# A change to a kernel

A Trainium2 kernel in Tile. Each change is traced through the code before it is run; then its result is given, and at the end why.

## The inputs

From the reference program:

~~~python
D_MODEL = 1024
BATCH = 1
SEQ = 512
DEPTH = 2
N_MIXERS = 4
MIX_WIDTH = D_MODEL
GROUP_WIDTH = MIX_WIDTH // N_MIXERS
S5_WIDTH = GROUP_WIDTH
S5_GROUP_CH = 16
S5_GROUPS = S5_WIDTH // S5_GROUP_CH
S5_STATE = 64
CONV_WIDTH = GROUP_WIDTH
CONV_K = 31
MLA_HEADS = 4
MLA_V_DIM = GROUP_WIDTH // MLA_HEADS
MLA_NOPE_DIM = MLA_V_DIM
MLA_ROPE_DIM = MLA_NOPE_DIM // 2
MLA_Q_RANK = GROUP_WIDTH
MLA_KV_RANK = GROUP_WIDTH // 2
GQA_HEADS = 4
GQA_KV_HEADS = 2
GQA_HEAD_DIM = GROUP_WIDTH // GQA_HEADS
D_FF = ((8 * D_MODEL // 3 + 127) // 128) * 128
FFN_CONV_K = 3
GRID_W = 64
Q_BLOCK = 128
ROPE_THETA = 10000.0
NORM_EPS = 1e-6
IN_SIZES = (S5_WIDTH, 2 * CONV_WIDTH, MLA_Q_RANK, MLA_KV_RANK, MLA_ROPE_DIM,
            GQA_HEADS * GQA_HEAD_DIM, GQA_KV_HEADS * GQA_HEAD_DIM, GQA_KV_HEADS * GQA_HEAD_DIM)
IN_COLS = sum(IN_SIZES)
IN_SPLIT_POINTS = tuple(int(v) for v in np.cumsum(IN_SIZES)[:-1])
kernel_name = 'hymba_style_s5_conformer_mla_gqa_encoder'
~~~

The reference program's inputs, by name, type and shape:

~~~text
x: float32 [1, 512, 1024]
attn_norm_g: float32 [2, 1024]
w_in: float32 [2, 1024, 1696]
s5_lam_re: float32 [2, 2, 16, 64]
s5_lam_im: float32 [2, 2, 16, 64]
s5_log_step: float32 [2, 2, 16]
s5_b_re: float32 [2, 2, 16, 64, 16]
s5_b_im: float32 [2, 2, 16, 64, 16]
s5_c_re: float32 [2, 2, 16, 16, 64]
s5_c_im: float32 [2, 2, 16, 16, 64]
s5_d: float32 [2, 256]
s5_w_glu: float32 [2, 256, 256]
s5_b_glu: float32 [2, 256]
conv_dw_w: float32 [2, 31, 256]
conv_dw_b: float32 [2, 256]
conv_ln_g: float32 [2, 256]
conv_ln_b: float32 [2, 256]
mla_q_norm_g: float32 [2, 256]
mla_w_uq: float32 [2, 256, 384]
mla_kv_norm_g: float32 [2, 128]
mla_w_ukv: float32 [2, 128, 512]
gqa_q_norm_g: float32 [2, 64]
gqa_k_norm_g: float32 [2, 64]
mix_norm_g: float32 [2, 4, 256]
w_out: float32 [2, 1024, 1024]
ffn_norm_g: float32 [2, 1024]
ffn_w_up: float32 [2, 1024, 5632]
ffn_conv_w: float32 [2, 3, 5632]
ffn_conv_b: float32 [2, 5632]
ffn_w_down: float32 [2, 2816, 1024]
final_norm_g: float32 [1024]
~~~

## The kernel

This version passes the check below. Parts that the changes do not touch are left out, as marked.

~~~python
import math
from contextlib import ExitStack
import concourse.bass as bass
import concourse.tile as tile
from concourse import mybir
from concourse._compat import with_exitstack
F32 = mybir.dt.float32
F32R = mybir.dt.float32r
I32 = mybir.dt.int32
AF = mybir.ActivationFunctionType
ALU = mybir.AluOpType
AX = mybir.AxisListType
PSUM = bass.MemoryType.PSUM
DRAM = bass.MemoryType.DRAM
P = 128
D = 1024
S = 512
L = 2
KT = D // P
DFF = 2816
NPAIR = DFF // P
PARTS = (6, 6, 6, 4)
OUTP = ((3,), (0, 1, 2))
CAPS = (3, 4, 4)
ORDER = ("SGMCpsgmyc", "SGMCsgmyc")
FAST = False
KEEPP = False
XPE = False
PE_TAPS = (0, 0)
EXPO = 'V'
NATIVE = ()
EARLY = (1, 0)
POST = False
CONV_PE = ((False, False), (False, False))
NOISE = 0.0
SEED = 0
EPS = 1e-6
G = 16
NS = 8
NC_ = S // NS
CK = 31
VEC = {}
_off = 0
for _n, _w in (
    ("attn_g", 8), ("ffn_g", 8), ("s5_d", 2), ("glu_b", 2), ("dw_w", 2 * CK), ("dw_t", 64), ("dw_b", 2),
    ("ln_g", 2), ("ln_b", 2), ("qn_g", 2), ("kvn_g", 1), ("gq_g", 1), ("gk_g", 1),
    ("mix_g", 8), ("fc_w", 3 * 2 * NPAIR), ("fc_b", 2 * NPAIR),
):
    VEC[_n] = (_off, _w)
    _off += _w
VECW = _off
CST = {}
_off = 0
for _n, _w in (
    ("ident", P), ("ones", P), ("blk", P), ("perm_g", P), ("perm_m", P),
    ("cos_g", S), ("sin_g", S), ("cos_m", S), ("sin_m", S), ("cmask", 64),
):
    CST[_n] = (_off, _w)
    _off += _w
CSTW = _off
NSLOT = 51
NBIG = 18
SLOTW = S + 3
XW = S + 32
S5W = 3 * G + 4 * G * 16
def _window(ap, dims, offset):
    return bass.AP(tensor=ap.tensor, offset=ap.offset + offset, ap=dims)
class _Ap:
    def __init__(self, base, chain, proto):
        self.base, self.chain, self.proto = base, chain, proto
    @property
    def shape(self):
        return self.proto.shape
    def _do(self, name, *a, **k):
        return _Ap(self.base, self.chain + ((name, a, k),), getattr(self.proto, name)(*a, **k))
    def __getitem__(self, i):
        return self._do("__getitem__", i)
    def rearrange(self, *a, **k):
        return self._do("rearrange", *a, **k)
    def bitcast(self, d):
        return self._do("bitcast", d)
    def window(self, dims, offset):
        return _Ap(self.base, self.chain + (("window", (dims, offset), {}),), _window(self.proto, dims, offset))
    def unsqueeze(self, d):
        return self._do("unsqueeze", d)
    def to_broadcast(self, s):
        return self._do("to_broadcast", s)
    def real(self):
        r = self.base.ap
        for name, a, k in self.chain:
            r = _window(r, *a) if name == "window" else getattr(r, name)(*a, **k)
        return r
class _Buf:
    def __init__(self, space, shape, dtype, words, ap=None):
        self.space, self.shape, self.dtype, self.words, self.ap = space, shape, dtype, words, ap
        self.writer, self.readers, self.users, self.at, self.cap = None, [], 0, None, None
class _Op:
    __slots__ = ("idx", "alts", "outs", "ins", "deps", "succ", "ndep", "ready", "rank", "bias", "eng", "done", "t0", "bufs")
def _free(ap):
    n = 1
    for d in ap.shape[1:]:
        n *= d
    return n
class _Plan:
    SETS = {"Exp": "exp", "Ln": "ln", "Tanh": "exp", "Sigmoid": "sig", "Silu": "silu", "Gelu_apprx_tanh": "gelu",
            "Sin": "silu"}
    def __init__(self, tc, pool, slots, banks, proto):
        self.tc, self.nc, self.pool = tc, tc.nc, pool
        self.slots, self.banks, self.proto = slots, banks, proto
        self.ops = []
        self.V, self.A, self.T, self.X, self.G = (_Eng(self, e) for e in ("V", "A", "T", "X", "G"))
        self.bias = 0
        self.made = 0
    def buf(self, space, shape, dtype, cap=None):
        words = 1
        for d in shape[1:]:
            words *= d
        if space != "ps":
            space = "t" if words <= 64 else "s" if words <= SLOTW else "b"
        b = _Buf(space, list(shape), dtype, words)
        b.cap = cap
        base = self.banks[0] if space == "ps" else self.proto
        return _Ap(b, (), self._view(base[:, :].bitcast(dtype), b))
    def _view(self, base, b):
        ap = base[0:b.shape[0], 0:b.words]
        if len(b.shape) > 2:
            names = "abcdef"[:len(b.shape) - 1]
            ap = ap.rearrange(f"p ({' '.join(names)}) -> p {' '.join(names)}",
                              **{c: s for c, s in zip(names, b.shape[1:])})
        return ap
    def _make(self, b):
        if b.space == "ps":
            b.ap = self._view(self.banks[b.at[1]], b)
            return
        cls, j = b.at
        self.made += 1
        t = self.pool.tile([128, b.words], b.dtype, tag=f"{cls}{j}", name=f"v{self.made}_{cls}{j}")
        b.ap = self._view(t, b)
    def fixed(self, ap):
        b = _Buf("fixed", list(ap.shape), None, 0, ap)
        return _Ap(b, (), ap)
    def add(self, alts):
# ... lines 143 to 145 left out
        for fn, a, k in alts[0][2] if alts[0][1] == "group" else [alts[0][1:4]]:
            op.outs += [z.base for z in (a[0], k.get("accum_out")) if isinstance(z, _Ap)]
            op.ins += [z.base for z in list(a[1:]) + list(k.values()) if isinstance(z, _Ap)]
            if fn == "matmul" and not k.get("start", True):
                op.ins.append(a[0].base)
        op.outs, op.ins = list(dict.fromkeys(op.outs)), list(dict.fromkeys(op.ins))
        deps = set()
        for b in op.ins:
            if b.writer is not None:
                deps.add(b.writer)
        for b in op.outs:
            if b.writer is not None:
                deps.add(b.writer)
            deps.update(b.readers)
# ... lines 160 to 164 left out
        op.deps = deps
        op.bias = self.bias
        for b in dict.fromkeys(op.ins + op.outs):
            b.users += 1
        self.ops.append(op)
        return op
    def tiled(self, mms):
        d = max(_cost("T", *m)[4] for m in mms) + 53.0 * (len(mms) - 1)
        return self.add([("T", "group", mms, {}, d, 0.0, 0.0)])
    def after(self, op, ap):
        op.deps.add(ap.base.writer)
    def run(self):
        ops = self.ops
        for op in ops:
            op.succ = []
            op.bufs = [b for b in dict.fromkeys(op.outs + op.ins) if b.space != "fixed"]
        for op in ops:
            for d in sorted(op.deps, key=lambda z: z.idx):
                d.succ.append(op)
        for op in reversed(ops):
            c = min(al[4] + al[5] for al in op.alts)
            m = c
            for s in op.succ:
                if op.alts[0][0] == "T" and s.alts[0][0] == "T" and s.outs[0] is op.outs[0]:
                    m = max(m, s.rank)
                else:
                    m = max(m, s.rank + c + 200.0)
            op.rank = m
        prio = [op.rank - self.BETA * op.idx + op.bias for op in ops]
        self.limit = dict(self.slots, ps=len(self.banks))
        ref, home = list(range(len(ops))), self.settle()
        best, self.spans = None, []
        for i in range(self.PASSES):
            got = self.forward(prio, ref, home, self.spans[-1] if i else None)
            self.spans.append(got[0])
            if best is None or got[0] < best[0]:
                best = got
            prio = self.backward(got[2], got[3])
            ref, home = got[1], {b: at[0] for b, at in got[5]}
        self.span, self.order = best[0], [ops[i] for i in best[1]]
        for op in ops:
            op.done, op.t0, op.eng = best[2][op.idx], best[4][op.idx], best[3][op.idx]
        for b, at in best[5]:
            b.at = at
    def settle(self):
# ... lines 210 to 213 left out
        for op in self.ops:
            for b in op.bufs:
                if b not in home:
                    home[b] = "b" if b.space == "s" and not left["s"] else b.space
                    left[home[b]] -= 1
                    if left[home[b]] < 0:
                        raise RuntimeError("the buffers do not fit: " + home[b])
            for b in op.bufs:
                users[b] -= 1
                if not users[b]:
                    left[home[b]] += 1
        return home
    def backward(self, fin, eng):
# ... lines 227 to 235 left out
        for op in ops:
            if not left[op.idx]:
                heapq.heappush(events, (eng[op.idx][5], 1, op.idx))
        n = 0
        while n < len(ops):
            for e in free:
                if free[e] > now + 1e-6 or not wait[e]:
                    continue
                _, i = heapq.heappop(wait[e])
# ... lines 245 to 253 left out
                for d in ops[i].deps:
# ... lines 255 to 257 left out
                    left[j] -= 1
                    if not left[j]:
                        heapq.heappush(events, (ready[j] + eng[j][5], 1, j))
            if n == len(ops):
                break
            if not any(free[e] <= now + 1e-6 and wait[e] for e in free):
                now = max(now, events[0][0])
            while events and events[0][0] <= now + 1e-6:
                _, k, i = heapq.heappop(events)
                if k:
                    heapq.heappush(wait[eng[i][0]], (-fin[i], i))
        return tail
    def forward(self, prio, ref, home, horizon):
# ... lines 271 to 279 left out
        users, where, kind, first, last = {}, {}, dict(home), {}, {}
# ... lines 281 to 313 left out
        def room(c, k, a, z):
            return z <= a or int(load[c][a:z].max()) + k <= limit[c]
# ... lines 316 to 346 left out
        def put(op):
            flex = len(op.alts) > 1
            for al in op.alts:
                bisect.insort(cand["F" if flex and al[0] == "V" else al[0]], (-prio[op.idx], op.idx, op, al))
# ... lines 351 to 353 left out
        while len(order) < n:
            progress = False
            for e in free:
# ... lines 357 to 359 left out
                for l in (("V", "F") if e == "V" else (e,)):
                    tries = 0
                    for z in cand[l]:
                        k = -z[0]
                        if bk is not None and k <= bk:
                            break
                        if e == "A":
                            st = self.act_of(z[3])
                            if st is not None and st != act_set:
                                k -= self.SWITCH
                                if bk is not None and k <= bk:
                                    continue
                        if tries > self.TRIES and z[2] is not ops[ref[head]]:
                            continue
                        got = fits(z[2])
                        if got is not None:
                            best, bk, bg = z, k, got
                        else:
                            tries += 1
                    if best is not None:
                        break
                if best is None:
                    continue
                progress = True
                op, al = best[2:]
                for z in op.alts:
                    l = cand["F" if len(op.alts) > 1 and z[0] == "V" else z[0]]
                    del l[bisect.bisect_left(l, (best[0], best[1]))]
                for b, c in bg:
                    if c != kind[b]:
                        load[kind[b]][first[b]:last[b] + 1] -= 1
                        load[c][first[b]:last[b] + 1] += 1
                        kind[b] = c
                    where[b] = (c, space[c].pop(0))
                    load[c][head:first[b]] += 1
                    if b.cap:
                        load[b.cap[0]][head:first[b]] += 1
                        held[b.cap[0]] = held.get(b.cap[0], 0) + 1
                started[pos[op.idx]] = True
                while head < n and started[head]:
                    head += 1
                for b in op.bufs:
                    u = users[b]
                    while u and started[u[-1]]:
                        u.pop()
                    z = u[-1] if u else head - 1
                    if z < last[b]:
                        load[kind[b]][max(0, z + 1):last[b] + 1] -= 1
                        if b.cap:
                            load[b.cap[0]][max(0, z + 1):last[b] + 1] -= 1
                        last[b] = z
                dur = al[4]
                if e == "A":
                    st = self.act_of(al)
                    if st is not None and st != act_set:
                        dur += 1300.0
                        act_set = st
# ... lines 417 to 425 left out
            if progress:
                hold[0] = self.HOLD
                continue
            if not events:
                hold[0] = 1e9
                continue
            now = max(now, events[0][0])
            while events and events[0][0] <= now + 1e-6:
                _, k, _, op = heapq.heappop(events)
                if k == 2:
# ... lines 436 to 451 left out
    PASSES = 10
    LAT = {("A", "V"): 140.0, ("V", "V"): 127.0, ("T", "V"): 196.0, ("T", "A"): 197.0, ("V", "A"): 200.0,
           ("A", "T"): 260.0, ("V", "T"): 256.0, ("A", "A"): 110.0, ("T", "T"): 12.0}
    WINDOW = 400
    NEAR = {"s": 4, "b": 1, "t": 1, "ps": 1}
    KEEP = {"s": 10, "b": 3, "t": 4, "ps": 2}
    SWITCH = 3000.0
    BETA = 50.0
    TRIES = 5
    HOLD = 60000.0
    def act_of(self, al):
        f = al[3].get("func") if "func" in al[3] else (al[2][2] if al[1] == "activation" else None)
        return None if f is None else self.SETS.get(str(f).split(".")[-1])
    def emit(self):
        eng = {"V": self.nc.vector, "A": self.nc.scalar, "T": self.nc.tensor, "X": self.nc.sync, "G": self.nc.gpsimd}
        def res(z):
            return z.real() if isinstance(z, _Ap) else z
        with self.tc.manual_schedule():
            for op in self.order:
                for b in op.outs:
                    if b.ap is None:
                        self._make(b)
                e, fn, a, k = op.eng[:4]
                for fn, a, k in a if fn == "group" else [(fn, a, k)]:
                    self.issued(op, getattr(eng[e], fn)(*[res(z) for z in a], **{n: res(z) for n, z in k.items()}))
    def issued(self, op, inst):
        pass
class _Eng:
    def __init__(self, plan, e):
        self._p, self._e = plan, e
    def __getattr__(self, fn):
        def call(*a, **k):
            return self._p.add([_cost(self._e, fn, a, k)])
        return call
def _psum(z):
    return isinstance(z, _Ap) and z.base.space == "ps"
def _cost(e, fn, a, k):
    n = _free(a[0])
# ... lines 490 to 513 left out
    elif e == "A":
        d = (65.0 if _psum(a[1]) else 95.0) + 0.82 * n
        if isinstance(k.get("bias"), _Ap):
            d += 90.0
        if isinstance(k.get("scale"), _Ap):
            d += 90.0
        if "accum_out" in k:
# ... lines 521 to 523 left out
    else:
        d = 470.0 if a[0].shape[0] == P and a[1].shape[0] == P else 640.0
        dma = max(90.0, a[0].shape[0] * n * 4 / 359.0)
    return (e, fn, a, k, d, (2000.0 + dma) if dma else 0.0, dma)
@with_exitstack
def trunk_kernel(
# ... lines 530 to 537 left out
    w_up: bass.AP,
    w_dn: bass.AP,
    vec: bass.AP,
    s5p: bass.AP,
    fin_g: bass.AP,
    cst: bass.AP,
    outT: bass.AP,
):
    nc = tc.nc
    const = ctx.enter_context(tc.tile_pool(name="const", bufs=1))
    psp = ctx.enter_context(tc.tile_pool(name="psp", bufs=1, space=PSUM))
    drp = ctx.enter_context(tc.tile_pool(name="drp", bufs=1, space=DRAM))
    uid = [0]
    def nm(s):
        uid[0] += 1
        return f"{s}{uid[0]}"
    c_sb = const.tile([P, CSTW], F32, name="c_sb")
    eps = const.tile([P, 1], F32, name="eps")
    xs_ = const.tile([P, KT, S], F32, name="xs_")
    fing_ = const.tile([P, KT], F32, name="fing_")
    vec_ = const.tile([P, L, VECW], F32, name="vec_")
    sums_ = const.tile([P, 2, P], F32R, name="sums_")
    slots = ctx.enter_context(tc.tile_pool(name="slots", bufs=1))
    banks = [psp.tile([P, S], F32, name=f"bank{i}") for i in range(8)]
    plan = _Plan(tc, slots, {"s": NSLOT, "b": NBIG, "t": 16}, banks, c_sb)
    V, A, T, X, GP = plan.V, plan.A, plan.T, plan.X, plan.G
    def sb(dtype=F32, shape=(P, S), cap=None):
        return plan.buf("sb", shape, dtype, cap)
    s2 = sb
    def b4(dtype=F32, shape=(P, 1024)):
        return sb(dtype, shape)
    def tiny(shape=(P, 1), dtype=F32):
        return sb(dtype, shape)
    def ps(shape=(P, S)):
        return plan.buf("ps", shape, F32)
    c_sb = plan.fixed(c_sb[:, :])
    X.dma_start(c_sb[:, 0:640], cst[:, 0:640])
    def cs(n):
        o, w = CST[n]
        return c_sb[:, o:o + w]
    ident, ones, blk, perm_g, perm_m = (cs(n) for n in ("ident", "ones", "blk", "perm_g", "perm_m"))
    cos_g, sin_g, cos_m, sin_m, cmask = (cs(n) for n in ("cos_g", "sin_g", "cos_m", "sin_m", "cmask"))
    ones_r, blk_r = plan.fixed(sums_[:, 0, :]), plan.fixed(sums_[:, 1, :])
    eps = plan.fixed(eps[:, :])
    V.memset(eps, EPS)
    V.tensor_copy(ones_r, ones)
    V.tensor_copy(blk_r, blk)
    x = [plan.fixed(xs_[:, k, :]) for k in range(KT)]
    for k in range(KT):
        X.dma_start(x[k], xT[k * P:(k + 1) * P, :])
    fing = plan.fixed(fing_[:, :])
    X.dma_start(fing, fin_g)
    vecs = {}
    def vcol(l, n, j=0):
        o, _ = VEC[n]
        return vecs[l][:, o + j:o + j + 1]
    def load_vec(l):
        vecs[l] = plan.fixed(vec_[:, l, :])
        X.dma_start(vecs[l], vec[l])
    def wget(src, n, cap=True):
        raw = sb(F32, (P, n), ("raw", CAPS[0]) if cap else None)
        hi = sb(F32R, (P, n), ("whi", CAPS[1]) if cap else None)
        lo = sb(F32R, (P, n), ("wlo", CAPS[2]) if cap else None)
        X.dma_start(raw, src)
        copy(hi, raw)
        V.tensor_sub(lo, raw, hi.bitcast(F32))
        return hi, lo
    def mm3(out, w, kts, xh, xl, stride, width, first=True, last=True):
        wh, wl = w
        n = len(kts)
        for i, k in enumerate(kts):
            sl = slice(i * stride, i * stride + width)
            T.matmul(out, wh[:, sl], xh[k], start=(first and i == 0), stop=False)
            T.matmul(out, wh[:, sl], xl[k], start=False, stop=False)
            T.matmul(out, wl[:, sl], xh[k], start=False, stop=(last and i == n - 1))
    def split2(src):
        t_ = b4(F32R, (P, 2, S))
        copy(t_[:, 0], src)
        V.tensor_sub(t_[:, 1], src, t_[:, 0].bitcast(F32))
        return t_
    def split(src):
        hi, lo = s2(F32R), s2(F32R)
        copy(hi, src)
        V.tensor_sub(lo, src, hi.bitcast(F32))
        return hi, lo
    def split_g(src, g):
        hi, lo = s2(F32R), s2(F32R)
        A.activation(hi, src, AF.Copy, scale=g)
        V.scalar_tensor_tensor(lo, src, g, hi.bitcast(F32), ALU.mult, ALU.subtract)
        return hi, lo
    def sumsq(tiles):
        acc = None
        for t in tiles:
            sq = s2()
            A.activation(sq, t, AF.Square)
            if acc is None:
                acc = sq
            else:
                V.tensor_add(acc, acc, sq)
        return acc
    def colsum(acc, mat=None):
        p_ = ps()
        if FAST:
            for i, t_ in enumerate(split(acc)):
                T.matmul(p_, ones_r if mat is None else mat, t_, start=(i == 0), stop=(i == 1))
        else:
            T.matmul(p_, ones if mat is None else blk, acc)
        return p_
    def rstd(acc, n, mat=None):
        return rstd_of(colsum(acc, mat), n)
    def rstd_pe(tiles, n):
        p_ = ps()
        for i, t in enumerate(tiles):
            sq = s2()
            A.activation(sq, t, AF.Square)
            T.matmul(p_, ones, sq, start=(i == 0), stop=(i == len(tiles) - 1))
        return rstd_of(p_, n)
    def rstd_of(p_, n):
        r = s2()
        A.activation(r, p_, AF.Ln, scale=1.0 / n, bias=eps)
        A.activation(r, r, AF.Exp, scale=-0.5)
        return r
    def evac_r(p_, r, keep=False):
        if r is None and keep:
            return p_
        o = s2()
        if r is None:
            copy(o, p_)
        else:
            V.tensor_mul(o, p_, r)
        return o
    def whole(t, n):
        return t[tuple(slice(None) for _ in range(n))]
    def copy(dst, src):
        plan.add([_cost("A", "copy", (dst, src), {}), _cost("V", "tensor_copy", (dst, src), {})])
    def mul(dst, src, col):
        plan.add([_cost("A", "activation", (dst, src, AF.Copy), {"scale": col}),
                  _cost("V", "tensor_scalar", (dst, src, col, None, ALU.mult), {})])
    s5w = {}
    x_d = [plan.fixed(drp.tile([P, XW], F32, name=f"x_d{j}")[:, :]) for j in range(2)]
    zero = tiny((P, 32))
    GP.memset(zero, 0.0)
    for j in range(2):
        X.dma_start(x_d[j][:, 0:CK // 2], zero[:, 0:CK // 2])
        X.dma_start(x_d[j][:, CK // 2 + S:], zero[:, CK // 2:])
    def s5_prep(l, bias=0.0):
        plan.bias = bias
        pl_ = tiny((P, 48))
        d1 = X.dma_start(pl_, s5p[l, :, 0:48])
        pp = b4()
        d2 = X.dma_start(pp, s5p[l, :, 48:])
        if l:
            plan.after(d1, x[KT - 1])
            plan.after(d2, x[KT - 1])
        lr, li, ls = (pl_[:, i * G:(i + 1) * G] for i in range(3))
        br, bi, cr, ci = (pp[:, i * 256:(i + 1) * 256].rearrange("p (g h) -> p g h", g=G) for i in range(4))
        sm = s2(shape=(P, 32, G))
        smi = tiny((P, G))
        cnt = [0]
        def t():
            cnt[0] += 1
            return sm[:, cnt[0] - 1, :]
        def expo(xin):
            E_ = GP if EXPO == 'G' else V
            xc, kf, r_, q, sc = t(), t(), t(), t(), t()
            E_.tensor_scalar(xc, xin, -87.0, 88.0, ALU.max, ALU.min)
            E_.tensor_scalar(kf, xc, 1.4426950408889634, 12582912.0, ALU.mult, ALU.add)
            E_.tensor_scalar(kf, kf, 12582912.0, None, ALU.subtract)
            E_.scalar_tensor_tensor(r_, kf, -0.693359375, xc, ALU.mult, ALU.add)
            E_.scalar_tensor_tensor(r_, kf, 2.12194440e-4, r_, ALU.mult, ALU.add)
            E_.tensor_scalar(q, r_, 1.0 / 5040.0, None, ALU.mult)
            for c in (720.0, 120.0, 24.0, 6.0, 2.0, 1.0):
                E_.scalar_tensor_tensor(q, q, 1.0 / c, r_, ALU.add, ALU.mult)
            E_.tensor_scalar(kf, kf, 127.0, 8388608.0, ALU.add, ALU.mult)
            E_.tensor_copy(smi.bitcast(I32), kf)
            E_.tensor_copy(sc, smi)
            E_.tensor_mul(q, q, sc)
            return q, sc
        plan.bias = bias
        q, sc = expo(ls)
        step = t()
# ... lines 719 to 734 left out
        A.activation(sn, ang, AF.Sin)
        A.activation(hs, ang, AF.Sin, scale=0.5)
        V.scalar_tensor_tensor(cm1, hs, -2.0, hs, ALU.mult, ALU.mult)
        V.scalar_tensor_tensor(a1m, cm1, 1.0, em1, ALU.add, ALU.mult)
# ... lines 739 to 814 left out
        def dram(n, w=4 * P, p=P):
            return plan.fixed(drp.tile([p, w], F32, name=nm(n))[:, :])
# ... lines 817 to 819 left out
        for q4 in range(4):
            gs = slice(4 * q4, 4 * q4 + 4)
            def bcast(e, m):
                return (e[:, gs, :].unsqueeze(3).to_broadcast([P, 4, NS, 16]),
                        m[:, gs, :].unsqueeze(2).to_broadcast([P, 4, NS, 16]))
            def cmul(er, ei, es, mr, md, ms, neg):
                o_r, o_i, t1 = (sb(shape=(P, 4, NS, 16)) for _ in range(3))
                V.tensor_tensor(o_r, *bcast(es, mr), ALU.mult)
                V.tensor_tensor(o_i, *bcast(er, md), ALU.mult)
                V.tensor_tensor(t1, *bcast(ei, ms), ALU.mult)
                V.tensor_tensor(o_i, o_i, o_r, ALU.add)
                V.tensor_tensor(o_r, o_r, t1, ALU.add if neg else ALU.subtract)
                return o_r, o_i
            plan.bias = 0.0
            yield
            plan.bias = bias
            wri = cmul(ex[:, 0, 0], ex[:, 0, 1], es[:, 0], bb[:, 0], bds[:, 0], bds[:, 1], False)
            for c_ in range(2):
                p_ = ps()
                for gi in range(4):
                    T.transpose(p_[:, gi * P:(gi + 1) * P], wri[c_][:, gi].rearrange("p s h -> p (s h)"), ident)
                wt = sb()
                copy(wt, p_)
                X.dma_start(wt_d[c_][q4], wt)
            plan.bias = 0.0
            yield
            plan.bias = bias
            gri = cmul(ex[:, 1, 0], ex[:, 1, 1], es[:, 1], cr, cds[:, 0], cds[:, 1], True)
            for c_ in range(2):
                X.dma_start(g_d[c_][q4], gri[c_].rearrange("p g s h -> p (g s h)"))
            bm = sb(shape=(P, 2, 4, 64))
            plan.after(GP.memset(bm, 0.0), gri[0])
            kp, kc = ps((P, 2, NS, 16)), ps((P, 4, 16))
            for c_ in range(2):
                copy(bm[0:64, c_, :, 0:16], bb[0:64, c_, gs, :])
# ... lines 855 to 869 left out
            for e in range(2):
                X.dma_start(k_d[q4][16 * e:16 * e + 16, :],
                            kq[64 * e:64 * e + 16].rearrange("p r l h -> p (r l h)"))
        plan.bias = 0.0
        s5w[l] = (wt_d, g_d, k_d, sct)
    def s5_front(l, up):
        wt_d, g_d, k_d, sct = s5w[l]
        u_d = plan.fixed(whole(drp.tile([NS, 256, NC_], F32, name=f"u_d{l}"), 3))
        for j in range(2):
            X.dma_start(u_d[:, P * j:P * j + P, :].rearrange("s h c -> h s c"), up[j])
        U = sb(shape=(P, G, NC_))
        X.dma_start(U, u_d.rearrange("s (h g) c -> (s h) g c", g=G))
        vv = []
        for hf in range(2):
            vv.append(sb(shape=(P, 2, 8, NC_)))
            for c_ in range(2):
                p_ = ps((P, 8, NC_))
                for q4 in range(2):
                    w_ = sb(shape=(P, 4, P))
# ... lines 889 to 894 left out
    def s5_scan(l, vv, hf):
        gs = slice(8 * hf, 8 * hf + 8)
        sc = s5w[l][3][:, :, :, gs, :]
        v5 = vv.rearrange("p c g (b i) -> p c g b i", i=8)
# ... lines 899 to 932 left out
    def s5_out(l, U, st):
        wt_d, g_d, k_d, sct = s5w[l]
        y_d = plan.fixed(whole(drp.tile([NS, 256, NC_], F32, name=f"y_d{l}"), 3))
# ... lines 936 to 994 left out
    def rope(src, perm, cos, sin):
        p_ = ps()
        T.matmul(p_, perm, src)
        t1, t2 = s2(), s2()
        V.tensor_mul(t1, src, cos)
        V.tensor_mul(t2, p_, sin)
        V.tensor_add(t1, t1, t2)
        return t1
    def vt_heads(vf):
        p_ = ps((P, 4, P))
        for kb in range(4):
            T.transpose(p_[:, kb, :], vf[:, kb * P:(kb + 1) * P], ident)
        v_ = s2(F32, (P, 4, P))
        copy(v_, p_)
        return [v_[:, :, 0:64], v_[:, :, 64:128]]
# ... lines 1010 to 1034 left out
        o_ = ps()
# ... lines 1036 to 1052 left out
    def group_norm(l, grp, y):
        r = rstd(sumsq(y), 256)
        out = []
        for j in range(2):
            m = s2()
            V.scalar_tensor_tensor(m, y[j], vcol(l, "mix_g", 2 * grp + j), r, ALU.mult, ALU.mult)
            out.append(split(m))
        return out
    def prenorm(l, g):
        xs = [split_g(x[k], vcol(l, g, k)) for k in range(KT)]
        r = rstd(sumsq(x), D)
        return [s_[0] for s_ in xs], [s_[1] for s_ in xs], r
    def mixing(l):
# ... lines 1066 to 1079 left out
        def proj(mt):
            p_ = ps()
            if l == 0 and mt in EARLY + NATIVE:
                w = sb(F32, (P, KT * P), ("raw", CAPS[0]))
                X.dma_start(w, w_in[l, mt])
                for k in range(KT):
                    T.matmul(p_, w[:, k * P:k * P + P], (xg if mt in EARLY else xn)[k], start=(k == 0), stop=(k == KT - 1))
                return p_, r if mt in EARLY else None
            split_x()
            w = wget(w_in[l, mt], KT * P)
            mm3(p_, w, range(KT), xh, xl, P, P)
            return p_, r if l else None
        def split_x():
            if not xh:
                hl = [split(xn[k]) for k in range(KT)]
                xh.extend(t_[0] for t_ in hl)
                xl.extend(t_[1] for t_ in hl)
        def conv_in():
            e["conv"] = []
            for j in range(2):
                val = evac_r(*proj(2 * j), True)
                gate = evac_r(*proj(2 * j + 1), True)
                g_, v_ = s2(), s2()
                A.activation(g_, gate, AF.Sigmoid)
                V.tensor_mul(v_, val, g_)
                val = v_
                e["conv"].append(val)
        def s5_in():
            e["up"] = []
            for j in range(2):
                u_ = s2(shape=(P, NS, NC_))
                p_, rr = proj(4 + j)
                u_v, p_ = u_.rearrange("p s c -> p c s")[:, :, ::-1], p_.rearrange("p (c s) -> p c s", s=NS)
                if rr is None:
                    copy(u_v, p_)
                else:
                    V.tensor_tensor(u_v, p_, rr.rearrange("p (c s) -> p c s", s=NS), ALU.mult)
                e["up"].append(u_)
        def gqa_in():
            e["k"] = evac_r(*proj(8), True)
            e["q"] = [evac_r(*proj(6 + j), True) for j in range(2)]
            e["v"] = evac_r(*proj(9))
        def mla_in():
            split_x()
            e["qlat"] = [evac_r(*proj(10 + j), KEEPP) for j in range(2)]
            e["kvlat"] = evac_r(*proj(12), KEEPP)
            raw, w = sb(F32, (P, KT, P), ("raw", CAPS[0])), sb(F32R, (P, KT, P), ("whi", CAPS[1]))
            X.dma_start(raw, w_in[l, 13].rearrange("p (k c) -> p k c", k=KT))
            copy(w[:, :, 0:64], raw[:, :, 0:64])
            V.tensor_sub(w[:, :, 64:128], raw[:, :, 64:128], w[:, :, 0:64].bitcast(F32))
            p_ = ps()
            T.matmul(p_, w[:, 0, :], xh[0], start=True, stop=False)
            for k in range(KT):
                T.matmul(p_[0:64], w[:, k, 0:64], xl[k], start=False, stop=False)
            for k in range(1, KT):
                T.matmul(p_, w[:, k, :], xh[k], start=False, stop=(k == KT - 1))
            kpe, kt1 = s2(), s2()
            copy(kt1[0:64], p_[64:128])
# ... lines 1138 to 1141 left out
        def prep():
            if l == 0:
                for _ in s5_prep(0):
                    pass
        def scan():
            e["U"], vv, e["u_d"] = s5_front(l, e["up"])
            e["st"] = [s5_scan(l, vv[hf], hf) for hf in range(2)]
        def s5_end():
            st_y = s5_out(l, e["U"], e["st"])
            e[0] = s5_tail(l, e["u_d"], st_y, wget(w_glu[l], 512, False))
        def gqa():
            gq = tiny()
            V.tensor_scalar(gq, vcol(l, "gq_g"), 64.0 ** -0.5, None, ALU.mult)
            qs, ks = [], []
            gvt = vt_heads(e["v"])
            for j in (2, 0, 1):
                t_ = e["k"] if j == 2 else e["q"][j]
                rq = rstd(sumsq([t_]), 64, blk_r)
                qn = s2()
                V.scalar_tensor_tensor(qn, t_, gq if j < 2 else vcol(l, "gk_g"), rq, ALU.mult, ALU.mult)
                hl = split2(rope(qn, perm_g, cos_g, sin_g))
                for hh in range(2):
                    src = slice(64 * hh, 64 * hh + 64)
                    if j < 2:
                        q_ = s2(F32R)
# ... lines 1167 to 1169 left out
                    else:
                        k_ = b4(F32R, (P, 2, S))
                        for d_ in (slice(0, 64), slice(64, 128)):
                            X.dma_start(k_[d_].bitcast(F32), hl[src].bitcast(F32))
                        ks.append(k_)
            e[3] = []
            for j in range(2):
                def scores(p_, hh, qb, j=j):
                    lhs = qs[2 * j + hh][:, qb * P:(qb + 1) * P]
                    T.matmul(p_, lhs, ks[j][:, 0], start=True, stop=False)
                    T.matmul(p_, lhs, ks[j][:, 1], start=False, stop=True)
                e[3].append(attend(scores, [gvt[j], gvt[j]]))
        def mla():
            qlat, kvlat, kpe = e["qlat"], e["kvlat"], e["kpe"]
            rql = rstd(sumsq(qlat), 256)
            rkv = rstd(sumsq([kvlat]), 128)
            gm = tiny((P, 2))
            o, _ = VEC["qn_g"]
            V.tensor_scalar(gm, vecs[l][:, o:o + 2], 96.0 ** -0.5, None, ALU.mult)
            qlh, qll = zip(*[split_g(qlat[j], gm[:, j:j + 1]) for j in range(2)])
            kvh, kvl = split_g(kvlat, vcol(l, "kvn_g"))
            wuq = wget(w_uq[l], 768, False)
            wukv = wget(w_ukv[l], 512, False)
            mq = []
            for m in range(3):
                p_ = ps()
                mm3(p_, (wuq[0][:, m * P:], wuq[1][:, m * P:]), [0, 1], qlh, qll, 384, P)
                mq.append(evac_r(p_, rql))
            mkv = []
            for m in range(4):
                p_ = ps()
                mm3(p_, (wukv[0][:, m * P:], wukv[1][:, m * P:]), [0], [kvh], [kvl], P, P)
                mkv.append(evac_r(p_, rkv))
            qpe = split2(rope(mq[2], perm_m, cos_m, sin_m))
# ... lines 1204 to 1212 left out
            for pr in range(2):
# ... lines 1214 to 1216 left out
                for hh in range(2):
                    h = 2 * pr + hh
                    src = slice(64 * hh, 64 * hh + 64)
                    q_, k_ = b4(F32R, (P, 2, S)), b4(F32R, (P, 2, S))
                    X.dma_start(q_[0:64].bitcast(F32), qn[src].bitcast(F32))
# ... lines 1222 to 1226 left out
                def scores(p_, hh, qb, qt=qt, kt_=kt_):
                    lh, ll = (qt[hh][0:96, c_, qb * P:(qb + 1) * P] for c_ in range(2))
                    T.matmul(p_, lh, kt_[hh][0:96, 0], start=True, stop=False)
                    T.matmul(p_, lh, kt_[hh][0:96, 1], start=False, stop=False)
                    T.matmul(p_, ll, kt_[hh][0:96, 0], start=False, stop=True)
                e[2].append(attend(scores, mvt[2 * pr:2 * pr + 2]))
        def conv():
            cv = []
            o, ot = VEC["dw_w"][0], VEC["dw_t"][0]
            for j in range(2):
                if not CONV_PE[l][j]:
                    acc = s2()
                    def tap(k, j=j):
                        z = o + CK * j + k
                        return vecs[l][:, z:z + 1]
                    A.activation(acc, e["conv"][j], AF.Identity, scale=tap(CK // 2), bias=vcol(l, "dw_b", j))
                    for k in range(CK):
                        d_ = k - CK // 2
                        a0, a1 = max(0, -d_), S - max(0, d_)
                        if d_:
                            V.scalar_tensor_tensor(acc[:, a0:a1], e["conv"][j][:, a0 + d_:a1 + d_], tap(k), acc[:, a0:a1],
                                                   ALU.mult, ALU.add)
                    cv.append(acc)
                    continue
                wt = b4(shape=(P, 16, 2, 32))
# ... lines 1252 to 1254 left out
                X.dma_start(x_d[j][:, CK // 2:CK // 2 + S], e["conv"][j])
                p_ = ps()
                for gg in range(2):
                    win = [s2(shape=(P, S + 3)) for _ in range(4)]
                    for i in range(4):
                        X.dma_start(win[i], x_d[j].window([[XW, 16], [4, 8], [1, S + 3]], XW * (32 * i + 16 * gg)))
                    for f_ in range(4):
                        plan.tiled([("matmul", (p_[32 * i:32 * i + 32], wt[:, 4 * i + f_, gg, :], win[i][:, f_:f_ + S]),
                                     {"start": gg + f_ == 0, "stop": gg + f_ == 4}) for i in range(4)])
                acc = s2()
                A.activation(acc, p_, AF.Identity, bias=vcol(l, "dw_b", j))
                cv.append(acc)
            cs = s2()
            V.tensor_add(cs, cv[0], cv[1])
            p_ = colsum(cs)
            for j in range(2):
                V.scalar_tensor_tensor(cv[j], p_, -1.0 / 256.0, cv[j], ALU.mult, ALU.add)
            rc = rstd(sumsq(cv), 256)
            e[1] = []
            for j in range(2):
                V.tensor_mul(cv[j], cv[j], rc)
                y_ = s2()
                A.activation(y_, cv[j], AF.Silu, scale=vcol(l, "ln_g", j), bias=vcol(l, "ln_b", j))
                e[1].append(y_)
        steps = dict(C=conv_in, S=s5_in, G=gqa_in, M=mla_in, p=prep, s=scan, y=s5_end, g=gqa, m=mla, c=conv)
        for n in ORDER[l]:
            steps[n]()
        for grps in OUTP:
            n = 2 * len(grps)
            m_ = [t_ for grp in grps for t_ in group_norm(l, grp, e[grp])]
            mh, ml = zip(*m_)
            for m in range(KT):
                w = wget(w_out[l, m, :, 2 * P * grps[0]:2 * P * grps[-1] + 2 * P], n * P)
                p_ = ps()
                mm3(p_, w, range(n), mh, ml, P, P)
                V.tensor_add(x[m], x[m], p_)
    def ffn(l, side):
        xh, xl, r = prenorm(l, "ffn_g")
        fw, _ = VEC["fc_w"]
        fb, _ = VEC["fc_b"]
        def up_tile(i):
            w = wget(w_up[l, i], KT * P)
            p_ = ps()
            mm3(p_, w, range(KT), xh, xl, P, P)
            u = evac_r(p_, r)
            def cw(k):
                return vecs[l][:, fw + 3 * i + k:fw + 3 * i + k + 1]
            y = s2()
            A.activation(y, u, AF.Identity, scale=cw(1), bias=vecs[l][:, fb + i:fb + i + 1])
            V.scalar_tensor_tensor(y[:, 1:S], u[:, 0:S - 1], cw(0), y[:, 1:S], ALU.mult, ALU.add)
            V.scalar_tensor_tensor(y[:, 0:S - 1], u[:, 1:S], cw(2), y[:, 0:S - 1], ALU.mult, ALU.add)
            return y
        def pair(j):
            g_ = up_tile(2 * j)
            u_ = up_tile(2 * j + 1)
            A.activation(g_, g_, AF.Silu)
            V.tensor_mul(g_, g_, u_)
            return split(g_)
        prods = []
        base = 0
        def down(k0, n):
            ph = {k: prods[k0 + k][0] for k in range(n)}
            pl = {k: prods[k0 + k][1] for k in range(n)}
            for m in range(KT):
                w = wget(w_dn[l, m, :, k0 * P:(k0 + n) * P], n * P)
                p_ = ps()
                mm3(p_, w, range(n), ph, pl, P, P)
                V.tensor_add(x[m], x[m], p_)
        pend = None
        for n in PARTS:
            for j in range(n):
                prods.append(pair(base + j))
                next(side, None)
                if j == 1 and pend is not None:
                    down(*pend)
                    pend = None
            if pend is not None:
                down(*pend)
            pend = (base, n)
            base += n
        down(*pend)
        for _ in side:
            pass
    X.dma_start(c_sb[:, 640:], cst[:, 640:])
    for l in range(L):
        load_vec(l)
        mixing(l)
        ffn(l, s5_prep(l + 1, -1e6) if l + 1 < L else iter(()))
    r = rstd(sumsq(x), D)
    for k in range(KT):
        o_ = s2()
        V.scalar_tensor_tensor(o_, x[k], fing[:, k:k + 1], r, ALU.mult, ALU.mult)
        X.dma_start(outT[k * P:(k + 1) * P, :], o_)
    plan.run()
    plan.emit()
def _prep(inputs):
    import numpy as np
    f = {k: np.asarray(v) for k, v in inputs.items()}
    a = {}
    a["xT"] = np.ascontiguousarray(f["x"][0].T)
    def tiles(w, cols):
        l, k, _ = w.shape
        n = cols.size // P
        t = w[:, :, cols].reshape(l, k // P, P, n, P)
        return np.ascontiguousarray(t.transpose(0, 3, 2, 1, 4).reshape(l, n, P, k))
    hg = np.arange(256).reshape(16, 16).T.reshape(-1)
    cols = []
    o_u, o_c, o_ql, o_kv, o_kp, o_q, o_k, o_v = 0, 256, 768, 1024, 1152, 1184, 1440, 1568
    for j in range(2):
        cols += list(o_c + 128 * j + np.arange(128))
        cols += list(o_c + 256 + 128 * j + np.arange(128))
    cols += list(o_u + hg)
    cols += list(o_q + np.arange(256)) + list(o_k + np.arange(128)) + list(o_v + np.arange(128))
    cols += list(o_ql + np.arange(256)) + list(o_kv + np.arange(128))
    sw = np.arange(32).reshape(2, 2, 8)[:, ::-1].reshape(-1)
    cols += list(o_kp + np.concatenate([np.arange(32), sw, np.arange(32), sw]))
    a["w_in"] = tiles(f["w_in"], np.array(cols))
    hd = np.arange(384).reshape(4, 96)
    c = np.concatenate([hd[:, :64].reshape(-1), hd[:, 64:].reshape(-1)])
    a["w_uq"] = np.ascontiguousarray(
        f["mla_w_uq"][:, :, c].reshape(L, 2, P, 384).transpose(0, 2, 1, 3).reshape(L, P, 768))
    hd = np.arange(512).reshape(4, 128)
    c = np.concatenate([hd[:, :64].reshape(-1), hd[:, 64:].reshape(-1)])
    a["w_ukv"] = np.ascontiguousarray(f["mla_w_ukv"][:, :, c])
    a["w_glu"] = np.ascontiguousarray(
        f["s5_w_glu"][:, hg][:, :, hg].reshape(L, 2, P, 256).transpose(0, 2, 1, 3).reshape(L, P, 512))
    rows = np.concatenate([hg, np.arange(256, 1024)])
    a["w_out"] = tiles(f["w_out"][:, rows], np.arange(D))
    c = np.arange(2 * DFF).reshape(2, NPAIR, P).transpose(1, 0, 2).reshape(-1)
    a["w_up"] = tiles(f["ffn_w_up"], c)
    a["w_dn"] = tiles(f["ffn_w_down"], np.arange(D))
    def colv(v):
        return v.reshape(L, -1, P).transpose(0, 2, 1)
    dw = np.zeros((L, 32, 256), np.float32)
    dw[:, :CK] = f["conv_dw_w"]
    parts = {
        "attn_g": colv(f["attn_norm_g"]),
        "ffn_g": colv(f["ffn_norm_g"]),
# ... lines 1393 to 1401 left out
        "gq_g": np.tile(f["gqa_q_norm_g"], (1, 2))[:, :, None],
        "gk_g": np.tile(f["gqa_k_norm_g"], (1, 2))[:, :, None],
# ... lines 1404 to 1408 left out
    def dp(v):
        return v.transpose(0, 1, 3, 2).reshape(L, P, G)
    ls = np.repeat(f["s5_log_step"][:, :, None, :], 64, axis=2).reshape(L, P, G)
    def bm(v):
        return v.transpose(0, 1, 3, 2, 4).reshape(L, P, 256)
    def cm(v):
        return v.transpose(0, 1, 4, 2, 3).reshape(L, P, 256)
    a["s5p"] = np.ascontiguousarray(np.concatenate(
        [dp(f["s5_lam_re"]), dp(f["s5_lam_im"]), ls, bm(f["s5_b_re"]), bm(f["s5_b_im"]),
         cm(f["s5_c_re"]), cm(f["s5_c_im"])], axis=2))
    a["fin_g"] = np.ascontiguousarray(f["final_norm_g"].reshape(KT, P).T)
    def tables(rd):
        m = rd // 4
        inv = np.float32(10000.0) ** (-np.arange(m, dtype=np.float32) / np.float32(m))
        tok = np.arange(S)
        row, col = (tok // 64).astype(np.float32), (tok % 64).astype(np.float32)
        ang = np.concatenate([np.tile(inv[:, None] * row, (2, 1)), np.tile(inv[:, None] * col, (2, 1))])
        sg = np.tile(np.repeat(np.array([-1.0, 1.0], np.float32), m), 2)
        n = P // rd
        return np.tile(np.cos(ang), (n, 1)), np.tile(np.sin(ang) * sg[:, None], (n, 1))
    def perm(rd):
        m = rd // 4
        idx = np.arange(P).reshape(-1, 2, m)[:, ::-1].reshape(-1)
        q = np.zeros((P, P), np.float32)
        q[idx, np.arange(P)] = 1.0
        return q
    cg, sg_ = tables(64)
    cm_, sm_ = tables(32)
    b_ = np.kron(np.eye(2, dtype=np.float32), np.ones((64, 64), np.float32))
    cst = {"ident": np.eye(P, dtype=np.float32), "ones": np.ones((P, P), np.float32), "blk": b_,
           "perm_g": perm(64), "perm_m": perm(32), "cos_g": cg, "sin_g": sg_, "cos_m": cm_, "sin_m": sm_,
           "cmask": np.kron(np.eye(32, dtype=np.float32).reshape(2, 16, 32).transpose(1, 0, 2).reshape(16, 64),
                            np.ones((8, 1), np.float32))}
    a["cst"] = np.ascontiguousarray(np.concatenate([cst[n] for n in CST], axis=1).astype(np.float32))
    return a
_INS = ["xT", "w_in", "w_uq", "w_ukv", "w_glu", "w_out", "w_up", "w_dn", "vec", "s5p", "fin_g", "cst"]
def kernel(**inputs):
# ... lines 1446 to 1449 left out
    from concourse.bass_utils import run_bass_kernel_spmd as _run
    nc = _bacc.Bacc("TRN2", target_bir_lowering=False, num_devices=1)
    laid = _prep(inputs)
    arrays, args = {}, []
    for name in _INS:
        arr = laid[name]
        arrays[f"in_{name}_dram"] = arr
        args.append(nc.dram_tensor(f"in_{name}_dram", arr.shape, _mybir.dt.from_np(arr.dtype), kind="ExternalInput").ap())
    args.append(nc.dram_tensor("out_dram", (D, S), _mybir.dt.float32, kind="ExternalOutput").ap())
# ... lines 1459 to 1464 left out
~~~

## The check

Each version is built for the chip and then run in the instruction-level simulator with its race detector on. The run must end, and the outputs must be finite and agree with the reference within bounds. A version can fail by a data race, a semaphore race, a deadlock, NaN or inf, wrong values, a read of memory that it has not written, or a refusal by the build. The simulator fills memory that was never written with NaN and refuses most reads of bytes that still belong to an earlier tile. Tile gives a tile its slot at its first write; tiles of one tag take their slots in the order in which the code first writes them, while other ready work may be reordered; a deadlock over slots is found when the kernel is built.

## Change 1, to the kernel above

~~~diff
--- before.py
+++ after.py
@@ -29,9 +29,9 @@
 PE_TAPS = (0, 0)
 EXPO = 'V'
 NATIVE = ()
-EARLY = (1, 0)
+EARLY = (4, 5)
 POST = False
-CONV_PE = ((False, False), (False, False))
+CONV_PE = ((True, False), (False, False))
 NOISE = 0.0
 SEED = 0
 EPS = 1e-6
@@ -602,14 +602,15 @@
         copy(hi, raw)
         V.tensor_sub(lo, raw, hi.bitcast(F32))
         return hi, lo
-    def mm3(out, w, kts, xh, xl, stride, width, first=True, last=True):
+    def mm3(out, w, kts, xh, xl, stride, width, cols=slice(0, S)):
         wh, wl = w
+        xh, xl = ({k: z[k][:, cols] for k in kts} for z in (xh, xl))
         n = len(kts)
         for i, k in enumerate(kts):
             sl = slice(i * stride, i * stride + width)
-            T.matmul(out, wh[:, sl], xh[k], start=(first and i == 0), stop=False)
+            T.matmul(out, wh[:, sl], xh[k], start=(i == 0), stop=False)
             T.matmul(out, wh[:, sl], xl[k], start=False, stop=False)
-            T.matmul(out, wl[:, sl], xh[k], start=False, stop=(last and i == n - 1))
+            T.matmul(out, wl[:, sl], xh[k], start=False, stop=(i == n - 1))
     def split2(src):
         t_ = b4(F32R, (P, 2, S))
         copy(t_[:, 0], src)
@@ -1320,6 +1321,34 @@
                 p_ = ps()
                 mm3(p_, w, range(n), ph, pl, P, P)
                 V.tensor_add(x[m], x[m], p_)
+        def finish(k0, n):
+            ph = {k: prods[k0 + k][0] for k in range(n)}
+            pl = {k: prods[k0 + k][1] for k in range(n)}
+            H = S // 2
+            ws = [wget(w_dn[l, m, :, k0 * P:(k0 + n) * P], n * P, False) for m in range(KT)]
+            r_ = None
+            for h in range(2):
+                cols = slice(H * h, H * h + H)
+                xf, acc = [], None
+                for m in range(KT):
+                    p_ = ps((P, H))
+                    mm3(p_, ws[m], range(n), ph, pl, P, P, cols)
+                    xf.append(s2(shape=(P, H)))
+                    V.tensor_add(xf[m], x[m][:, cols], p_)
+                s_ = ps((P, H))
+                for m in range(KT):
+                    sq = s2(shape=(P, H))
+                    A.activation(sq, xf[m], AF.Square)
+                    T.matmul(s_, ones, sq, start=(m == 0), stop=(m == KT - 1))
+                mark = tiny()
+                A.activation(mark, xh[0][:, 0:1].bitcast(F32) if r_ is None else r_[:, 0:1], AF.Ln)
+                r_ = s2(shape=(P, H))
+                A.activation(r_, s_, AF.Ln, scale=1.0 / D, bias=eps)
+                A.activation(r_, r_, AF.Exp, scale=-0.5)
+                for m in range(KT):
+                    o_ = s2(shape=(P, H))
+                    V.scalar_tensor_tensor(o_, xf[m], fing[:, m:m + 1], r_, ALU.mult, ALU.mult)
+                    X.dma_start(outT[m * P:(m + 1) * P, cols], o_)
         pend = None
         for n in PARTS:
             for j in range(n):
@@ -1332,7 +1361,10 @@
                 down(*pend)
             pend = (base, n)
             base += n
-        down(*pend)
+        if l + 1 < L:
+            down(*pend)
+        else:
+            finish(*pend)
         for _ in side:
             pass
     X.dma_start(c_sb[:, 640:], cst[:, 640:])
@@ -1340,11 +1372,6 @@
         load_vec(l)
         mixing(l)
         ffn(l, s5_prep(l + 1, -1e6) if l + 1 < L else iter(()))
-    r = rstd(sumsq(x), D)
-    for k in range(KT):
-        o_ = s2()
-        V.scalar_tensor_tensor(o_, x[k], fing[:, k:k + 1], r, ALU.mult, ALU.mult)
-        X.dma_start(outT[k * P:(k + 1) * P, :], o_)
     plan.run()
     plan.emit()
 def _prep(inputs):
~~~

### Trace

1. The diff, hunk by hunk.
   - `EARLY` goes from `(1, 0)` to `(4, 5)`. In layer 0 the two S5 input tiles take the F32 matmul on `xg`, and conv tiles 0 and 1 take the split path.
   - `CONV_PE[0][0]` becomes True. Layer 0, `j=0` of the convolution runs the TensorE branch with `x_d[0]`, `wt`, eight `win` buffers and one bank.
   - `mm3` loses `first`/`last` and gains `cols`; both moving operands are sliced.
   - `finish(k0, n)` is new. It holds eight uncapped weight pairs, half-width banks, `xf`, `s_`, `mark`, `r_` and `o_`, and writes `outT`.
   - Layer 1 calls `finish` in place of its last `down`.
   - The old final norm and output loop is removed.

2. `EARLY`, S5 side. With `l=0, j=0`, `proj(4)` loads `w`, multiplies by `xg[k]` for k = 0..7 (start at 0, stop at 7) and returns `p_, r`. Does the caller apply the factor? `if rr is None: copy(u_v, p_) else: V.tensor_tensor(u_v, p_, rr.rearrange(...), ALU.mult)` does. There is one PSUM input, one SBUF input, and both views are [P, 64, 8]. The Trainium skill's PSUM page allows VectorE at most one tensor input from PSUM, and this keeps to it. `j=1` uses tile 5 in the same way. The definitions of `xg` and `xn` are among the lines left out.

3. `EARLY`, conv side. `proj(0)` and `proj(1)` now reach `split_x()` and `return p_, r if l else None`, so r is None. With `keep=True`, `evac_r` returns the bank itself. `A.activation(g_, gate, AF.Sigmoid)` reads one bank, and `V.tensor_mul(v_, val, g_)` reads one bank and one slot. `e["conv"]` stores `v_`, which is in SBUF, so a later DMA from it is legal. Calling `split_x` from an earlier or later step does no harm, because `if not xh` fills the lists once.

4. `CONV_PE[0][0]`, the padding. Which bytes of `x_d[0]` does `win` read, and were they written? Width is XW = 544. Zeros go to columns 0..14 and 527..543 (17 columns, from `zero[:, 15:32]`, which `GP.memset` wrote). Data goes to 15..526. The window `[[XW,16],[4,8],[1,S+3]]` reaches column 28 + 514 = 542. The highest row is 32·3 + 16 + 15 = 127. Every byte is written, and `window` keeps the same base, so the planner's `writer` edge from the data DMA holds. That DMA in turn depends on the pad writes through the same base.

5. `CONV_PE`, the sums. Output token t with shift s and offset f reads column t + 4s + f, which is tap k = 4s + f with the 15-column pad: the correct alignment. For each `i` the four column tiles write partitions 32i..32i+31, each in its own quadrant. `start` is true only at gg = 0, f = 0, and `stop` at gg = 1, f = 3 (sum 4). Does a start in quadrant 1 clear quadrant 0? The Trainium skill's PSUM page makes the zero region bank × written quadrants, so it does not. The construction of `wt` lies in left-out lines of `conv`. `win` is 515 words, which equals SLOTW, so it stays in class "s".

6. `mm3`. With the default `slice(0, S)` each operand is a full 512 columns. Callers pass lists, tuples or dicts; `z[k]` for k in `kts` works on all three. Visible callers give (P, S) tiles. No visible caller uses `first` or `last`; `s5_tail` is left out, and nothing is claimed about it. The accumulation flags are unchanged for the visible calls: start on i = 0's first product, stop on the last.

7. `finish`, operands and banks. The last part has n = 4, so k0 = 18 and `ws` holds eight hi/lo pairs of 512 words, 16 slots. `prods[18..21]` hold 8 slots, `xf` 8, one `xh[0]`, plus a few of `raw`, `sq`, `r_`, `o_`: under NSLOT = 51 in program order. `p_` is [P, 256] in a whole bank; first trip columns 0..255, second 256..511. `s_` has its own bank, start at m = 0 and stop at m = 7. `V.tensor_add(xf[m], x[m][:, cols], p_)` has one PSUM input.

8. `finish`, ordering. Does `x[m]` already hold the previous `down`? With PARTS (6, 6, 6, 4) the third part's `down` runs at j = 1 of the fourth, so its `V.tensor_add(x[m], x[m], p_)` is the recorded writer before `finish` reads. The output equals x plus the last product, times `fing` and `r_`, as the removed block computed. `fing` was loaded at the top. The two halves of `outT` are disjoint.

9. `finish`, the line `A.activation(mark, xh[0][:, 0:1].bitcast(F32) if r_ is None else r_[:, 0:1], AF.Ln)`. At h = 1 it reads `r_`, the result of an Exp, which is positive. At h = 0, `r_` is None and it reads `xh[0]`. What values are there? `prenorm` makes it with `split_g`: `A.activation(hi, src, AF.Copy, scale=g)`, the signed residual stream of layer 1 times a gain, token 0, 128 channels. No Square and no clamp stands between. No scale or bias is given on the Ln either, so about half the partitions would take the logarithm of a negative number.

10. Does anything consume `mark`? Nothing reads it; it serves only to bring the Ln table in early. The outputs therefore stay finite. The instruction itself still writes a NaN for each negative input, on every schedule, since the value does not depend on order. The check counts NaN that appears on the way. Whether the simulator inspects an unread result is not printed; the Trainium skill does not say.

11. The removed block. It read `x` after layer 1, and `finish` replaces all eight output tiles over both halves; no other reader of the final `x` remains.

12. Weighing. The S5 and conv rerouting, the windowed reads, the flags and the half-width output all close. The one place that does not close is the first `mark`, a logarithm of signed data, certain on every schedule. The forecast is NaN on the way, with a pass possible if only outputs are inspected.

Verdict before the run: it produces NaN or inf (chance of passing: 40 in 100).

### Result

The version produced NaN or inf.

~~~text
NonfiniteError: dt.float32@v1361_s42_7502_set:[[512, 128], [1, 1]]_acted has 55 nan elements, 42.96875%
~~~

## Trying a fix

Step 9 found it. In the message, 55 of 128 is 42.96875%, and `[[512, 128], [1, 1]]` is one column of a 512-word tile: `xh[0][:, 0:1]`, not the one-word `mark`; `acted` fits the Ln taken on it. The layer's `r` is positive.

~~~diff
--- before.py
+++ after.py
@@ -1342,5 +1342,5 @@
                     T.matmul(s_, ones, sq, start=(m == 0), stop=(m == KT - 1))
                 mark = tiny()
-                A.activation(mark, xh[0][:, 0:1].bitcast(F32) if r_ is None else r_[:, 0:1], AF.Ln)
+                A.activation(mark, (r if r_ is None else r_)[:, 0:1], AF.Ln)
                 r_ = s2(shape=(P, H))
                 A.activation(r_, s_, AF.Ln, scale=1.0 / D, bias=eps)
~~~

At h = 0 the Ln now reads `r` from `prenorm`, an Exp result of ordinary size, so its logarithm is finite; the second half is as before. `r` lives until the first `mark` instead of `xh[0]`, one 512-word slot for another, so the space total holds. The plan may shift slightly, and a fault in the rest of `finish` or a wrong value in the convolution branch could still show. These weigh little. Chance of passing: 88 in 100.

The patched version passed the check.

The run confirms that with `r` in place of `xh[0]` the check ends without NaN or inf; the patched version was not run on a chip. The patch cures the fault: the logarithm is now taken of a positive value. Both `mark` instructions stay, so no part of the change is lost, though the first now waits for the Exp that writes `r`. Feeding it the constant `ones` would also give a finite result, without that wait.

## Why change 1 failed

The rule that decides comes from the message: a non-finite activation result stops the run even when nothing reads it. Before the change the printed Ln lines were protected by their operand: `rstd_of` takes Ln of a sum of squares, scaled by `1.0 / n`, with `eps` as bias. The first `mark` had neither a Square nor a bias. Nothing reads `mark`, so the outputs did not depend on it. By the code a chip's outputs would not be harmed; only the checker objects.

The trace in hindsight. The forecast made before the run was right. Step 9 decided it; its "about half the partitions" compares with 55 of 128. Step 10 left open whether an unread result is inspected; the message settles that it is. Steps 2, 5 and 6 left the definitions of `xg` and `xn`, the building of `wt`, and `s5_tail` to lines left out. The failing run stopped at the Ln and said nothing on the stores after it; the patched version ran through them and passed.

To carry over. When an activation is added only to bring a function's table in early, check the sign and range of the operand it reads on the first trip as well as later ones, because this simulator stops at a NaN in an activation's result even when nothing consumes it.
